# A change to a kernel

A Trainium2 kernel in raw Bass. Each change is traced through the code before it is run; then its result is given, and at the end why.

## The inputs

From the reference program:

~~~python
D_MODEL = 1024
BATCH = 1
SEQ = 256
DEPTH = 2
N_A_LAYERS = DEPTH // 2
N_B_LAYERS = DEPTH - N_A_LAYERS
D_SSM = D_MODEL
SSM_GROUP = 16
N_GROUPS = D_SSM // SSM_GROUP
STATE = 64
N_HEADS = 16
HEAD_DIM = 64
D_ATT = N_HEADS * HEAD_DIM
D_FF = 2816
CONV_W = 3
Q_BLOCK = 128
EPS = 1e-6
DT_MIN = 1e-3
DT_MAX = 1e-1
N_HEADS_A = 16
N_KV_A = 4
HEAD_DIM_A = 64
WINDOW = 128
N_HEADS_B = 8
KEY_DIM_B = 128
VAL_DIM_B = 128
CONV_K = 4
CHUNK = 64
NUM_BUCKETS = 32
MAX_DISTANCE = 128
DN_ALPHA = (2 * DEPTH) ** 0.25
DN_BETA = (8 * DEPTH) ** -0.25
LN_EPS = 1e-5
NORM_EPS = 1e-6
NEG_INF = -1e30
Q_A = N_HEADS_A * HEAD_DIM_A
KV_W = N_KV_A * HEAD_DIM_A
QK_B = N_HEADS_B * KEY_DIM_B
V_B = N_HEADS_B * VAL_DIM_B
CONV_CH = 2 * QK_B + V_B
SPLIT_SIZES = (Q_A, KV_W, KV_W, CONV_CH, N_HEADS_B, N_HEADS_B, V_B, 2 * D_MODEL)
N_IN = sum(SPLIT_SIZES)
SPLIT_POINTS = tuple(int(s) for s in np.cumsum(SPLIT_SIZES)[:-1])
_drawn_inputs = setup_inputs
def setup_inputs(seed=0):
    out = dict(first_inputs(seed))
    for name, value in second_inputs(seed + 1).items():
        if name != "x":
            out[name + "_2"] = value
    return out
def setup_inputs(seed=0):
    import zlib
    import numpy as np
    out = dict(_drawn_inputs(seed))
    spreads = {}
    factors = {'norm_mix': 5.139,
     'norm_ffn': 2.668,
     'norm_kv': 5.112,
     'norm_final': 2.723,
     'ssm_a_re': 8.0,
     'ssm_b_re': 3.231,
     'ssm_b_im': 3.204,
     'ssm_c_re': 3.255,
     'ssm_c_im': 3.207,
     'ffn_conv_b': 7.917,
     'dn_norm_g_2': 6.942,
     'sinks_2': 8.0,
     'rel_bias_2': 3.131}
    for name, (base, spread) in spreads.items():
        noise = np.random.default_rng([zlib.crc32(name.encode()), seed]).standard_normal(out[name].shape)
        drawn = base * np.exp(spread * noise) if base else spread * noise
        out[name] = __import__('jax').numpy.asarray(drawn.astype(out[name].dtype))
    for name, factor in factors.items():
        out[name] = (out[name] * factor).astype(out[name].dtype)
    return out
~~~

## The kernel

This version passes the check below. Parts that the changes do not touch are left out, as marked.

~~~python
import math
from contextlib import ExitStack
import numpy as np
import concourse.bass as bass
from concourse import mybir
F32 = mybir.dt.float32
F32R = mybir.dt.float32r
ALU = mybir.AluOpType
ACT = mybir.ActivationFunctionType
AX_X = mybir.AxisListType.X
P = 128
SEQ = 256
D = 1024
KT = D // P
# ... lines 15 to 23 left out
GROUPS, GH, ST = 64, 16, 64
PAIRS = GROUPS // 2
Q = 4
NC_ = SEQ // Q
A1, A4_, F0, A8_, A16, A32, POWERS = 0, 3, 4, 8, 9, 10, 11
RING = 4
HEADS, HD = 16, 64
# ... lines 31 to 39 left out
PK, PN = 4, 512
RAW, SPL = 2, 3
# ... lines 42 to 50 left out
SIDE = CONV_COLS + 3
# ... lines 52 to 143 left out
def build(nc, T, out):
# ... lines 145 to 147 left out
    with es:
# ... lines 149 to 151 left out
        def sem(name):
            if name not in sems:
                sems[name] = es.enter_context(nc.semaphore(name))
            return sems[name]
# ... lines 156 to 159 left out
        CA = sb("CA", [P, 4, Q, 2, P], F32, s0)
# ... lines 161 to 185 left out
        uT = sb("uT", [P, KT, SEQ], F32, s1)
        Bm = sb("Bm", [P, 2, PAIRS, Q, 32], F32, s1)
        bu = sb("bu", [P, 2, PAIRS, NC_], F32, s1)
        CT = sb("CT", [P, 2, PAIRS, GH], F32, s1)
        Kbd = sb("Kbd", [P, 2, Q, P], F32, s1)
        tmpv = sb("tmpv", [P, 2, 1024], F32, s1)
        Dsel = sb("Dsel", [P, 8, GH], F32, s1)
# ... lines 193 to 204 left out
        stage = uT[:, 0:3, :].rearrange("p a (b c) -> p (a b) c", c=P)
        c_n = gb[:, :, :].rearrange("p r (f d s) -> p r f d s", f=8, d=2)
        by_chunks = Bm[:, 0].rearrange("p k l c -> p (k l c)")[:, 0:2048].rearrange("p (g n) -> p g n", g=4)
        bu_flat = bu[:, :, :, :].rearrange("p r k c -> p (r k c)")
        b_n = bu_flat[:, 3072:4096].rearrange("p (r k h) -> p r k h", r=2, h=GH)
        bdw = bu_flat[:, 1024:1024 + DEPTH * KT * 16].rearrange("p (i k n) -> p i k n", i=DEPTH, n=16)
        bq = bu[:, :, :, :].rearrange("p r k (q c) -> p r k q c", c=8)
        W = cst[:, P:P + POWERS * 4 * PAIRS].rearrange("p (q s k) -> p q s k", s=4, k=PAIRS)
# ... lines 213 to 218 stand in the diff
        u_lags = xn_flat.rearrange("p (k n) -> p k n", n=NC_)
        V1 = xn_flat.rearrange("p (k q r c) -> p r k q c", q=4, r=2, c=8)
        gb_flat = gb[:, :, :].rearrange("p r d -> p (r d)")
        V2 = gb_flat[:, 0:1024].rearrange("p (r k q c) -> p r k q c", r=2, q=2, c=8)
        V3 = gb_flat[:, 1024:1536].rearrange("p (r k c) -> p r k c", r=2, c=NC_ // 8)
        lags = gb_flat[:, 1536:2048].rearrange("p (f l h) -> p f l h", f=8, l=Q)
# ... lines 225 to 294 left out
        use, filled = {}, {}
# ... lines 296 to 413 left out
        def bank_parts(name, j):
            u = place(name, j)
            return [(turn_banks[half] if u is None else acc[(u + half) % 2])[:, :].rearrange("p (n s t) -> p n s t", n=2, s=2) for half in range(2)]
# ... lines 417 to 439 left out
        class Steps:
# ... lines 441 to 445 left out
            def settle(self, but=0):
                self.eng.wait_ge(self.sem, self.n - but)
        def wait_evacuated(eng, u):
            eng.wait_ge(acc_freed[u % 2], u // 2 + 1)
# ... lines 450 to 455 left out
        def _(sp):
            sp.dma_start(pn[:, 0, :], T["ssm_a_re"][0].rearrange("(k a) p -> k (a p)", a=2)).then_inc(sem("ssm_a_in"), 16)
            sp.dma_start(pn[:, 1, :], T["ssm_a_im"][0].rearrange("(k a) p -> k (a p)", a=2)).then_inc(sem("ssm_a_in"), 16)
            sp.dma_start(pn[:, 2, 0:2], T["ssm_log_dt"][0].rearrange("(k a) -> k a", a=2)).then_inc(sem("ssm_a_in"), 16)
# ... lines 460 to 465 stand in the diff
                        sp.dma_start(c_n[:, r, :, dup, :], T[name][0].rearrange("(f q) h p -> (q h) f p", q=8)).then_inc(sem("ssm_c_in"), 16)
                sp.dma_start(cst[:, C_PAIR:], T["const_masks"][:, C_PAIR:]).then_inc(sem("masks_in"), 16)
            def parameters():
                sp.dma_start(bdw[:, :, :, :], T["w_in_2"][:, :, 4608:4624].rearrange("i (k p) n -> p i k n", p=P)).then_inc(sem("bdw_in"), 16)
                sp.dma_start(row[:, :, 0, :], T["a_log_2"].partition_broadcast(P)).then_inc(sem("misc_in"), 16)
                sp.dma_start(row[:, :, 1, :], T["dt_bias_2"].partition_broadcast(P)).then_inc(sem("misc_in"), 16)
                sp.dma_start(snk[:, :, :], T["sinks_2"].partition_broadcast(P)).then_inc(sem("misc_in"), 16)
                sp.dma_start(dng[:, :, :], T["dn_norm_g_2"].partition_broadcast(P)).then_inc(sem("misc_in"), 16)
            for p, (w, index, k0, kt, (c0, c1)) in enumerate(panels):
# ... lines 475 to 478 left out
                    src = src[i]
                src = src[k0 * P:(k0 + kt) * P, :].rearrange("(k p) n -> p k n", p=P)
                if p == 2:
                    input_map()
# ... lines 483 to 489 stand in the diff
                    sp.wait_ge(sem("E_ready"), 4)
                    sp.dma_start(cst[:, P:C_PAIR], T["const_masks"][:, P:C_PAIR]).then_inc(sem("masks_in"), 16)
                slot, half = raw[:, p % RAW, 0:kt, :], PN // 2
                if c1 == c0 + half:
                    sp.dma_start(slot, src[:, :, c0:c0 + PN]).then_inc(raw_loaded[p % RAW], 32)
                else:
                    sp.dma_start(slot[:, :, 0:half], src[:, :, c0:c0 + half]).then_inc(raw_loaded[p % RAW], 16)
                    sp.dma_start(slot[:, :, half:PN], src[:, :, c1:c1 + half]).then_inc(raw_loaded[p % RAW], 16)
            for n in range(2 * TT):
                t, c = n // 2, slice(n % 2 * PN, n % 2 * PN + PN)
                sp.wait_ge(sem("out_ready"), n + 1)
                sp.dma_start(out[0, t * P:t * P + P, c], x[:, t, c]).then_inc(sem("out_stored"), 16)
            sp.wait_ge(sem("out_stored"), 32 * TT)
        @block.gpsimd
        def _(pool):
            step = Steps(pool, "pool_steps")
            tt = nc.gpsimd.tensor_tensor
            ts = nc.gpsimd.tensor_scalar
            def do(ins):
                step(ins)
                step.settle()
            step(nc.gpsimd.memset(nrm[:, 1, :], -0.5))
            nc.gpsimd.memset(Bm[0:ST, :, :, :, GH:32].rearrange("p r k l h -> p (r k l) h"), 0.0).then_inc(sem("Bm_cleared"), 1)
            for i, ((name, n, first),) in enumerate(COLUMN_TILES[2:], 2):
                pool.dma_start(stage[0:n, i, :], rows_of(name)[first:first + n, :]).then_inc(sem("conv_cols_in"), 16)
            step.settle()
            def inverse_root(name):
                for t in range(TT):
                    one = slice(t, t + 1)
                    pool.wait_ge(sem("var_ready"), TT * norms[name] + t + 1)
                    tt(nrm[:, 3, one], nrm[:, 0, one], nrm[:, 1, one], ALU.pow).then_inc(sem("root_ready"), 1)
# ... lines 521 to 527 left out
            for p in range(4):
                pool.wait_ge(panel_used, p + 1)
                pool.sem_inc(lo_ready, 1)
# ... lines 531 to 548 left out
            for i in range(DEPTH):
                inverse_root(f"ln0_{i}")
                for c in range(PORTIONS):
# ... lines 552 to 557 left out
                    tt(biasL[:, hs, :], biasL[:, hs, :], bc(const(C_NEGU), 1, PORTION), ALU.add).then_inc(sem("bias_ready"), 1)
# ... lines 559 to 572 left out
        def _(act):
# ... lines 574 to 582 left out
            def split_hi(p):
                if p >= n_panels:
                    return
                act.wait_ge(raw_loaded[p % RAW], 32 * (p // RAW + 1))
                if p >= SPL:
                    act.wait_ge(panel_used, p - SPL + 1)
                kt = panels[p][3]
                A(w_hi[:, p % SPL, 0:kt, :], raw[:, p % RAW, 0:kt, :], ACT.Copy).then_inc(hi_ready, 1)
# ... lines 591 to 601 left out
            def tsplit(name, gain=None, bias=None, groups=range(4), to=xT):
                to_hi = to[:, :, 0, :]
                for g in groups:
# ... lines 605 to 607 left out
                    if gain is None:
                        A(to_hi[:, 2 * g:2 * g + 2, :], tr, ACT.Copy).then_inc(sem("xhi_ready"), 2)
# ... lines 610 to 617 left out
            def ffn(f):
                def gate(j, u):
# ... lines 620 to 623 left out
                    if j in MERGED:
                        act.wait_ge(panel_used, gemms[f"up{f}"][j][-1] + 1)
                        for half, v in enumerate(bank_parts(f"up{f}", j)):
                            A(folds[:, j % 2, 2 * half:2 * half + 2], v[:, :, 1], ACT.Copy).then_inc(sem("fold_copied"), 1)
# ... lines 628 to 630 left out
                    if f < 2:
# ... lines 632 to 636 left out
                        split_hi(gemms[f"up{f}"][j][-1] + SPL)
# ... lines 638 to 641 left out
                def hidden(j, u):
# ... lines 643 to 646 left out
                    A(hT_hi[:, 2 * j:2 * j + 2, :], hbuf[:, (f * 11 + j) % 2], ACT.Copy).then_inc(sem("hhi_ready"), 1)
# ... lines 648 to 651 left out
            step(A(par[:, 0:2, :], acc[u % 2][:, 0:2 * PAIRS].rearrange("p (q k) -> p q k", q=2), ACT.Copy))
            A(par[:, 2, :], acc[u % 2][:, 2 * PAIRS:3 * PAIRS], ACT.Exp).then_inc(*freed(u))
            step.settle()
            act.sem_inc(sem("par_ready"), 1)
            act.sem_inc(hi_ready, 4)
# ... lines 657 to 662 left out
            A(cols[:, 0, 0:n], acc[u % 2][:, 0:n], ACT.Copy).then_inc(*freed(u))
            wait_evacuated(act, u)
            gain, _ = gain_of("mix0")
            for g in range(4):
                act.wait_ge(sem("first_turned"), g + 1)
                for k in range(2 * g, 2 * g + 2):
                    A(xf[:, k, :], trp[g][:, k % 2 * SEQ:(k % 2 + 1) * SEQ], ACT.Copy, scale=gain[:, k:k + 1]).then_inc(sem("xfull_ready"), 1)
                if g == 1:
                    step.settle()
# ... lines 672 to 676 left out
            for i, parts in enumerate(COLUMN_TILES[1:], 1):
                n = sum(q[1] for q in parts)
                step(A(cols[:, i, 0:n], acc[u % 2][:, i * P:i * P + n], ACT.Copy))
            step.settle()
            A(ftab, acc[u % 2][0:HEADS, 0:P], ACT.Copy).then_inc(*freed(u))
            def ssm_in(j):
                def evacuate(_, u):
                    wait_filled(act, u)
                    of = A4(u).rearrange("p f (c q j) -> p j f q c", c=8, q=8)
                    for at in range(Q):
                        ins = A(uT[:, 4 * j:4 * j + 4, at * NC_:at * NC_ + NC_].rearrange("p f (q c) -> p f q c", c=8), of[:, at], ACT.Copy)
                        if at < Q - 1:
                            step(ins)
# ... lines 690 to 702 stand in the diff
                    A(BT[:, f].rearrange("p k r m -> p (k r m)"), turn_banks[f][:, :], ACT.Copy).then_inc(sem("BT_copied"), 1)
                    return
                u = use["BT"] + f - 2
                wait_filled(act, u)
# ... lines 707 to 715 stand in the diff
                act.wait_ge(sem("CT_turned"), r + 1)
                v = turn_banks[r][:, :].rearrange("p (f k a h) -> p f k a h", f=8, k=4, a=2)
                for a in range(2):
                    rows = slice(a * ST, a * ST + ST)
# ... lines 720 to 725 stand in the diff
            act.wait_ge(sem("bdw_in"), 16)
            A(bdw_hi[:, :, :, :], bdw[:, :, :, :], ACT.Copy).then_inc(sem("bdw_hi_ready"), 1)
            def driven(f):
                act.wait_ge(sem("bu_filled"), f + 1)
                if f == 4:
# ... lines 731 to 745 stand in the diff
            split_hi(5)
            act.wait_ge(sem("K_ready"), 4)
            A(lags.rearrange("p f l h -> p (f l h)"), trp[0][:, :], ACT.Copy).then_inc(sem("lags_ready"), 1)
            act.wait_ge(sem("masks_in"), 16)
            act.wait_ge(sem("lags_ready"), 1)
            def within(h):
# ... lines 752 to 755 left out
                for g in range(8):
                    A(Kbds[h % 2][:, :, :, g * GH:g * GH + GH], lags[:, 2 * h:2 * h + 2], ACT.Copy, scale=const(C_PAIR + g, 1)).then_inc(sem("Kbd_ready"), 1)
            for h in range(4):
                within(h)
            act.wait_ge(sem("ftab_stored"), 16)
            for q in range(4):
# ... lines 762 to 767 stand in the diff
                ins = A(y_gelu[q % 2], y_tiles(2 * q, 2), ACT.Gelu_apprx_tanh)
                if q % 2:
                    ins.then_inc(*freed(use["y"] + q // 2))
                    wait_evacuated(act, use["y"] + q // 2)
                else:
# ... lines 773 to 780 stand in the diff
                wait_filled(act, u)
                A(hbuf[:, j % 2], A2(u)[:, :, PN // 2:PN], ACT.Sigmoid).then_inc(sem("glu_gate"), 1)
            gemm("glu", glu, columns=3)
            act.wait_ge(sem("glu_added"), 2)
            act.wait_ge(sem("first_tokens"), residuals["glu"] + 1)
            u = use["glu"] + 3
            for t in range(TT):
                if t:
                    split_hi(gemms["glu"][3][0] + SPL)
                    wait_filled(act, u)
                A(hbuf[:, 1, t], A2(u)[:, t, PN // 2:PN], ACT.Sigmoid).then_inc(sem("glu_gate"), 1)
            split_hi(gemms["glu"][3][1] + SPL)
            tsplit("ffn0", *gain_of("ffn0"))
            ffn(0)
            tsplit("mix1", *gain_of("mix1"), to=qx)
            def queries(j, u):
                wait_filled(act, u)
                A(qT[:, 4 * j:4 * j + 4, :], A4(u), ACT.Copy, scale=HD ** -0.5).then_inc(*freed(u))
                if j == 0:
                    tsplit("kv", *gain_of("kv"))
            def keys_out(j, u):
                wait_filled(act, u)
                A(kT[:, 4 * j:4 * j + 4, :], A4(u), ACT.Copy).then_inc(*freed(u))
            def values_out(j):
                u = use[f"v{j}"]
                wait_filled(act, u)
                A(vn_[:, :, j * PN:(j + 1) * PN], A2(u), ACT.Copy).then_inc(*freed(u))
            def softplus(half):
                for i in range(4 * half, 4 * half + 4):
                    act.wait_ge(*spot_freed(f"z{i}"))
                    step(A(spS[:, 2 * i:2 * i + 2, :], zS[:, 2 * i:2 * i + 2, :], ACT.Abs))
                step.settle()
                for n in range(2 * half, 2 * half + 2):
                    step(A(spS[:, 4 * n:4 * n + 4, :], spS[:, 4 * n:4 * n + 4, :], ACT.Exp, scale=-1.0))
                step.settle()
                for n in range(2 * half, 2 * half + 2):
# ... lines 817 to 823 left out
            split_hi(gemms["v0"][0][0] + SPL)
            values_out(0)
            split_hi(gemms["v0"][0][1] + SPL)
            softplus(1)
            split_hi(gemms["v1"][0][0] + SPL)
            values_out(1)
            split_hi(gemms["v1"][0][1] + SPL)
            for i in range(8):
                weights(i)
            for j in range(2):
                u = use["oT"] + j
                wait_filled(act, u)
                A(xT_hi[:, 4 * j:4 * j + 4, :], A4(u), ACT.Copy).then_inc(sem("ohi_ready"), 1)
# ... lines 837 to 840 left out
            for i in range(DEPTH):
                ffn(2 + 2 * i)
                tsplit(f"ln0_{i}", *gain_of(f"ln0_{i}"))
                def win(j, u):
                    if j < CONV_COLS:
                        wait_filled(act, u)
                        for n in range(4):
                            c = 4 * j + n
                            A(qkT[:, c, :], A4(u)[:, n], ACT.Copy, scale=cols[:, 4 + i, 3 * CONV_T + c:3 * CONV_T + c + 1]).then_inc(sem("tap4_ready"), 1)
                    elif j < CONV_COLS + 2:
                        wait_filled(act, u)
                        c = 4 * (j - CONV_COLS)
                        A(qaT[:, c:c + 4, :], A4(u), ACT.Copy, scale=HD ** -0.5).then_inc(*freed(u))
                    else:
# ... lines 855 to 859 left out
                        A(va[:, :, :], acc[u % 2][:, 512:1024].rearrange("p (t n) -> p t n", t=TT), ACT.Copy).then_inc(*freed(u))
# ... lines 861 to 893 left out
                A(sm[:, 10:12], trp[1][:, 0:4 * DH].rearrange("p (t q h) -> p q t h", t=TT, h=DH), ACT.Copy).then_inc(sem("logs_ready"), 1)
# ... lines 895 to 902 left out
                def attended(n):
                    u = use[f"oa{i}_{n}"]
                    wait_filled(act, u)
                    A(qaT[:, n, :], acc[u % 2][:, 0:SEQ], ACT.Copy).then_inc(*freed(u))
                def gate_columns(j):
                    for t in range(TT):
                        if j < SIDE + 2:
                            to = sz[:, t, (j - SIDE) * PN:(j - SIDE + 1) * PN]
                        else:
                            g, c = divmod(j - SIDE - 2, 2)
                            to = gates[:, t, g, c * PN:(c + 1) * PN]
                        A(to, trp[2 + t][:, :], ACT.Copy).then_inc(sem("gate_columns"), 1)
# ... lines 915 to 947 left out
                for h in range(2):
                    for n in range(2):
                        wait_evacuated(act, use[f"oa{i}_{4 * h + 2 + n}"])
                    A(xT_hi[:, 4 * h:4 * h + 4, :], qaT[:, 4 * h:4 * h + 4, :], ACT.Copy).then_inc(sem("ahi_ready"), 1)
# ... lines 952 to 954 left out
                for t in range(TT):
                    wait_evacuated(act, use[f"qk{i}"] + 2 * t)
                    wait_evacuated(act, use[f"qk{i}"] + 2 * t + 1)
                    for b in range(2):
                        A(Lc[side(b), t], L[side(b), t, :, side(b)], ACT.Copy).then_inc(sem(f"L_blocks{t}"), 1)
# ... lines 960 to 963 left out
                for lv in range(1, SMALL):
                    for t in range(TT):
                        act.wait_ge(sem(f"Y_filled{t}"), SMALL * i + lv)
                        A(Ys[:, t], small_bank(trp[t]), ACT.Copy).then_inc(sem(f"Y_copied{t}"), 1)
                    if lv == 1:
                        split_hi(gemms[f"brA{i}_0"][0][0] + SPL)
                for t in range(TT):
                    wait_evacuated(act, use[f"Z{i}_{SMALL - 1}_{t}"])
                    for b in range(2):
                        A(U[side(b), t, :, side(b)], UT[side(b), t, 0], ACT.Copy).then_inc(sem(f"U_ready{t}"), 1)
                    act.wait_ge(sem(f"Y_filled{t}"), SMALL * (i + 1))
                    A(Ys[side(1), t], small_bank(trp[t])[side(1)], ACT.Copy).then_inc(sem(f"Y_copied{t}"), 1)
                split_hi(gemms[f"brA{i}_0"][0][1] + SPL)
                def copied(d, to):
                    u = use[f"dl{i}"] + d
                    wait_filled(act, u)
                    A(to, A8(u), ACT.Copy).then_inc(*freed(u))
# ... lines 981 to 1006 left out
        def _(dve):
            step = Steps(dve, "dve_steps")
            V_ = nc.vector
            def do(ins):
                step(ins)
                step.settle()
# ... lines 1013 to 1078 left out
            def tsplit(name, gain=None, bias=None, groups=range(4), to=xT):
                to_hi, to_lo = to[:, :, 0, :], to[:, :, 1, :]
                for g in groups:
# ... lines 1082 to 1084 left out
                    ks = slice(2 * g, 2 * g + 2)
                    if gain is None:
                        V_.tensor_tensor(to_lo[:, ks, :], tr, to_hi[:, ks, :].bitcast(F32), ALU.subtract).then_inc(sem("xlo_ready"), 2)
# ... lines 1088 to 1138 left out
            def ffn(f, to, eps, center=False, scale=None, nat=None):
                def gate(j, u):
                    hn = f * 11 + j
                    h, (g, up) = hbuf[:, hn % 2], up_tiles(f, j)
                    if j in MERGED:
# ... lines 1144 to 1151 left out
                        else:
                            ins.then_inc(*freed(u + 1))
                            dve.wait_ge(sem("gate_folded"), n)
                            dve.sem_inc(*freed(u))
# ... lines 1156 to 1178 left out
                gemm(f"down{f}", add_to_x(f"down{f}", to, eps, center, scale, nat), hold=2)
            tt, ts, stt = V_.tensor_tensor, V_.tensor_scalar, V_.scalar_tensor_tensor
            def pr(i):
                return par[:, i, :]
            V_.memset(Bm[ST:P, :, :, :, 0:GH].rearrange("p r k l h -> p (r k l) h"), 0.0).then_inc(sem("Bm_cleared"), 1)
            for t in range(TT):
# ... lines 1185 to 1188 left out
                if t == 0:
                    dve.wait_ge(sem("par_ready"), 1)
                    wait_evacuated(dve, use["par"])
                    do(tt(par[:, 3:5, :], par[:, 0:2, :], bc(pr(2), 1, 2), ALU.mult))
                    dve.sem_inc(sem("mag_in"), 1)
# ... lines 1194 to 1200 left out
            dve.sem_inc(sem("angle_ready"), 1)
            do(tt(par[:, 7:9, :], par[:, 0:2, :], par[:, 0:2, :], ALU.mult))
            do(tt(pr(9), pr(7), pr(8), ALU.add))
# ... lines 1204 to 1207 left out
            def powers(to, of, n, by):
                t1, t2 = (tmpv[:, i, 0:n * 2 * PAIRS].rearrange("p (n r k) -> p n r k", n=n, r=2) for i in range(2))
                v = W[:, of:of + n]
                step(tt(t1, v[:, :, 0:3:2, :], bc(bc(W[:, by, 0, :], 1, 2), 1, n), ALU.mult))
                do(tt(t2, v[:, :, 2::-2, :], bc(W[:, by, 1:3, :], 1, n), ALU.mult))
                do(tt(W[:, to:to + n, 0:3:2, :], t1, t2, ALU.add))
                negated(to, to + n)
# ... lines 1215 to 1217 left out
            do(tt(W[:, A1, 0:3:2, :], par[:, 10:12, :], bc(pr(5), 1, 2), ALU.mult))
# ... lines 1219 to 1221 left out
            step(tt(pr(4), pr(3), pr(0), ALU.mult))
            step(tt(pr(7), im, pr(1), ALU.mult))
            step(tt(pr(8), im, pr(0), ALU.mult))
            do(tt(pr(2), pr(3), pr(1), ALU.mult))
            step(tt(pr(4), pr(4), pr(7), ALU.add))
            do(tt(pr(8), pr(8), pr(2), ALU.subtract))
            step(tt(W[:, F0, 0, :], pr(4), pr(9), ALU.mult))
            do(tt(W[:, F0, 2, :], pr(8), pr(9), ALU.mult))
# ... lines 1230 to 1234 left out
            wide = [tmpv[:, i, :].rearrange("p (r k h) -> p r k h", r=2, h=GH) for i in range(2)]
            deep = [tmpv[:, i, :].rearrange("p (r l k h) -> p r l k h", r=2, l=Q, h=GH) for i in range(2)]
            def input_rows(g):
                ks = slice(8 * g, 8 * g + 8)
                for r in range(2):
                    step(tt(deep[0][:, r], bc(b_n[:, r, ks], 1, Q), bc(W[:, F0:F0 + Q, 0, ks], 3, GH), ALU.mult))
# ... lines 1241 to 1252 stand in the diff
            powers(A8_, A4_, 1, A4_)
            powers(A16, A8_, 1, A8_)
            powers(A32, A16, 1, A16)
            dve.wait_ge(sem("masks_in"), 16)
            wait_evacuated(dve, use["cols"])
            wait_evacuated(dve, use["ftab"])
# ... lines 1259 to 1264 stand in the diff
                do(tt(CA[:, :, j].rearrange("p q r m -> p r q m"), a, b, ALU.add))
            def advance(to, old, new, power, ks=slice(0, PAIRS)):
                n, c = ks.stop - ks.start, to.shape[-2] * 8
                t1, t2 = (tmpv[:, i, 0:2 * n * c].rearrange("p (r k q c) -> p r k q c", r=2, k=n, c=8) for i in range(2))
                q = c // 8
                for r in range(2 if q > 1 else 1):
                    rs = slice(r, r + 1) if q > 1 else slice(0, 2)
                    shape = [P, rs.stop - rs.start, n, q, 8]
                    step(tt(t1[:, rs], old[:, rs], bc(bc(bc(W[:, power, 0, ks], 1, shape[1]), 3, q), 4, 8), ALU.mult))
                for r in range(2 if q > 1 else 1):
                    rs = slice(r, r + 1) if q > 1 else slice(0, 2)
                    other = old[:, 1 - r:2 - r] if q > 1 else old[:, ::-1]
                    step(tt(t2[:, rs], other, bc(bc(W[:, power, 1:3, ks][:, rs], 3, q), 4, 8), ALU.mult))
                step.settle(2 if q > 1 else 1)
                do(tt(t1, t1, new, ALU.add))
                do(tt(to, t1, t2, ALU.add))
# ... lines 1281 to 1283 left out
            for g in range(4):
                if g < 3:
                    output_rows(g + 1)
                if g == 1:
                    dve.sem_inc(sem("lag_rows_ready"), 1)
                dve.wait_ge(sem("bu_copied"), 2 * (g + 1))
                ks = slice(8 * g, 8 * g + 8)
                if g == 2:
                    dve.sem_inc(sem("CA_ready"), 1)
                advance(V1[:, :, ks], bq[:, :, ks, 0::2], bq[:, :, ks, 1::2], A4_, ks)
            advance(V2, V1[:, :, :, 0::2], V1[:, :, :, 1::2], A8_)
            advance(V3.unsqueeze(3), V2[:, :, :, 0:1], V2[:, :, :, 1:2], A16)
            def output_rest(q):
                dve.wait_ge(sem("yhi_ready"), q + 1)
                ks = slice(2 * q, 2 * q + 2)
                V_.tensor_tensor(xT_lo[:, ks, :], y_gelu[q % 2], xT_hi[:, ks, :].bitcast(F32), ALU.subtract).then_inc(sem("ylo_ready"), 1)
            step(V_.memset(E[:, :, :, 0, 0], 0.0))
            do(V_.tensor_copy(E[:, :, :, 0, 1], V3[:, :, :, 0]))
            t1, t2 = (tmpv[:, i, 0:2 * PAIRS].rearrange("p (r k) -> p r k", r=2) for i in range(2))
            for c in range(2, 8):
                e = E[:, :, :, 0, c - 1]
                step(tt(t1, e, bc(W[:, A32, 0, :], 1, 2), ALU.mult))
                step(tt(t2, e[:, ::-1], W[:, A32, 1:3, :], ALU.mult))
                step.settle(1)
                do(tt(t1, t1, V3[:, :, :, c - 1], ALU.add))
                do(tt(E[:, :, :, 0, c], t1, t2, ALU.add))
            advance(E[:, :, :, 4:5], E[:, :, :, 0:1], V2[:, :, :, 0:1], A16)
            advance(E[:, :, :, 2::4], E[:, :, :, 0::4], V1[:, :, :, 0::2], A8_)
            for g in range(4):
                ks = slice(8 * g, 8 * g + 8)
                advance(E[:, :, ks, 1::2], E[:, :, ks, 0::2], bq[:, :, ks, 0::2], A4_, ks)
                dve.sem_inc(sem("E_ready"), 1)
# ... lines 1316 to 1396 left out
            for i in range(DEPTH):
# ... lines 1398 to 1431 left out
                dve.sem_inc(sem("dt_raw"), 1)
# ... lines 1433 to 1470 left out
                def decays():
# ... lines 1472 to 1485 left out
                    dve.sem_inc(sem("G_ready"), 1)
# ... lines 1487 to 1491 left out
                def decay(q):
# ... lines 1493 to 1497 left out
                    dve.sem_inc(sem("decay_log"), 1)
# ... lines 1499 to 1528 left out
                def scaled_rows(u, to, by):
                    wait_filled(dve, u)
                    V_.tensor_tensor(to, A8(u), bc(by, 2, P), ALU.mult).then_inc(*freed(u))
# ... lines 1532 to 1561 left out
                def scaled_keys(t):
                    dve.wait_ge(sem("keys_turned"), TT * i + t + 1)
                    to, by = (ktl, sm[:, 7, 0]) if t == 0 else (kbg, sm[:, 6, 1])
                    V_.tensor_tensor(to, turn_banks[1][:, :].rearrange("p (h m) -> p h m", m=P), bc(by, 2, P), ALU.mult).then_inc(sem("keys_scaled"), 1)
                for lv in range(1, SMALL):
                    for t in range(TT):
                        u = use[f"Z{i}_{lv}_{t}"]
                        wait_filled(dve, u)
                        if lv == SMALL - 1:
# ... lines 1571 to 1573 left out
                            dve.sem_inc(*freed(u))
# ... lines 1575 to 1588 left out
                for t in range(TT):
# ... lines 1590 to 1593 left out
                    dve.sem_inc(sem(f"U_ready{t}"), 1)
                    dve.sem_inc(*freed(u))
# ... lines 1596 to 1617 left out
                dve.sem_inc(sem("o_raw"), 1)
# ... lines 1619 to 1629 left out
                dve.sem_inc(sem("o_raw"), 1)
# ... lines 1631 to 1666 left out
        def _(pe):
# ... lines 1668 to 1851 left out
            for h in range(2):
                ins = mm(a[h * ST:h * ST + ST, 2 * PAIRS:3 * PAIRS], pn[:, 2, h:h + 1].to_broadcast([PAIRS, ST]), cst[0:PAIRS, C_ID:C_ID + PAIRS],
# ... lines 1854 to 1879 left out
            def inputs(name, between, later=None):
                out = A4(use[name])
                claim(use[name])
                for p in gemms[name][0]:
                    pe.wait_ge(raw_loaded[p % RAW], 32 * (p // RAW + 1))
                    _, _, k0, kt, _ = panels[p]
                    for k in range(kt):
                        pe.wait_ge(sem("xfull_ready"), k0 + k + 1)
# ... lines 1888 to 1894 stand in the diff
                        between()
            def turned_inputs(f):
                a = turn_banks[f] if f < 2 else claim(use["BT"] + f - 2)
                if f % 2 == 0:
                    pe.wait_ge(sem("Bm_ready"), f // 2 + 1)
                for k in range(4):
                    for r in range(2):
                        at = (2 * k + r) * P
                        ins = nc.tensor.transpose(a[:, at:at + P], Bm[:, r, 4 * f + k].rearrange("p l c -> p (l c)"), ident)
                ins.then_inc(*((sem("BT_turned"), 1) if f < 2 else (acc_ready, 1)))
            def driven(f):
# ... lines 1906 to 1912 stand in the diff
                    wait_evacuated(pe, use["BT"] + f - 2)
                o = trp[1 + f % 3][:, :].rearrange("p (k r c) -> p k r c", k=4, r=2)
                for k in range(4):
                    for r in range(2):
                        ins = mm(o[:, k, r], BT[:, f % RING, k, r, :], u_lags[:, 4 * f + k, :], start=k == r == 0, stop=True, skip_group_check=True)
                ins.then_inc(sem("bu_filled"), 1)
            def response(f):
                o = trp[0][:, :].rearrange("p (f l h) -> p f l h", f=8, l=Q)
                for r in range(2):
                    for k in range(4):
                        rows, pair = slice(32 * k, 32 * k + 32), 4 * f + k
                        at = pair % 8 * GH
                        mm(o[rows, f, 0, :], Bm[:, r, pair, 0, :], CT[:, r, pair, :], start=f == r == 0, stop=r == 1, skip_group_check=True)
                        mm(o[rows, f, 1:Q, :], Bm[:, r, pair, 0, :], CA[:, pair // 8, 0:Q - 1, r, at:at + GH], start=False, stop=r == 1, skip_group_check=True)
            def two_turned():
                turned_inputs(0)
# ... lines 1929 to 1940 stand in the diff
                driven(2 * g + 1)
            pe.wait_ge(sem("lag_rows_ready"), 1)
            for f in range(8):
                response(f)
            pe.wait_ge(sem("Dsel_ready"), 1)
            o = trp[0][:, :].rearrange("p (f l h) -> p f l h", f=8, l=Q)
            for f in range(8):
                for k in range(4):
                    rows = slice(32 * k, 32 * k + 32)
                    ins = mm(o[rows, f, 0, :], ident[:, rows], Dsel[:, f, :], start=False, stop=True, skip_group_check=True)
                    if f == 7:
                        ins.then_inc(sem("K_ready"), 1)
            wait_evacuated(pe, use["ssm_in0"])
            wait_evacuated(pe, use["ssm_in1"])
            pe.wait_ge(sem("bu_copied"), 8)
            keep_warm(8)
            for f in range(8):
                if f % 4 == 0:
                    claim(use["y"] + f // 4)
                y = y_tiles(f)[:, 0].rearrange("p (c q j) -> p j q c", q=8, j=Q)
                at = uT[:, f, :].rearrange("p (j q c) -> p j q c", j=Q, c=8)
                pe.wait_ge(sem("Kbd_ready"), 8 * (f // 2 + 1))
                for j in range(Q):
                    ins = mm(y[:, j:Q], Kbds[f // 2 % 2][:, f % 2, j, :], at[:, 0:Q - j], start=j == 0 and f % 2 == 0, stop=False, skip_group_check=True)
                ins.then_inc(sem("within_done"), 1)
            def outputs_by_chunk(g):
# ... lines 1967 to 1969 left out
                o = turn_banks[g % 2][:, :].rearrange("p (a n h) -> p a n h", a=2, h=GH)[:, :, 0:4 * Q].rearrange("p a (j k) h -> p a j k h", k=4)
                for k in range(4):
                    for r in range(2):
                        for a in range(2):
                            for f in range(2):
                                rows, at = slice(a * ST, a * ST + ST), f * 64 + k * GH
                                ins = mm(o[f * NC_:f * NC_ + NC_, a, :, k, :], E[rows, r, 8 * g + 4 * f + k], CA[rows, g, :, r, at:at + GH],
# ... lines 1977 to 1979 left out
            def outputs_by_channel(g):
                pe.wait_ge(sem("chunks_copied"), g + 1)
                y = y_tiles(2 * g, 2).rearrange("p f (c q j) -> p f q c j", q=8, j=Q)
                for j in range(Q):
                    ins = mm(y[:, :, :, :, j], by_chunks[:, g, j * P:j * P + P], ident, start=False, stop=j == Q - 1, skip_group_check=True)
                ins.then_inc(sem("across_done"), 1)
            def gated_inputs(q):
# ... lines 1987 to 1989 left out
                ks = (2 * q, 2 * q + 1)
                def products(tokens_of, w, first=False, last=False):
                    for k in ks:
# ... lines 1993 to 2038 left out
            def scores(i):
                a = claim_spot(f"z{i}")
                for h in range(2):
                    rows = slice(HD * h, HD * h + HD)
# ... lines 2043 to 2079 left out
            for i in range(DEPTH):
# ... lines 2081 to 2110 left out
                def scores(n):
                    u = use[f"s{i}_{n}"]
                    a = claim(u)
                    for h in range(2):
                        rows = slice(HD * h, HD * h + HD)
# ... lines 2116 to 2126 left out
                def attend(n):
# ... lines 2128 to 2130 left out
                    for h in range(2):
                        rows = slice(HD * h, HD * h + HD)
# ... lines 2133 to 2149 left out
                def decay(q):
                    a = claim(use[f"decay{i}_{q}"])
                    rows = slice(32 * q, 32 * q + 32)
# ... lines 2153 to 2185 left out
                def branch_a(half, t):
                    p = gemms[f"brA{i}_0"][0][half]
                    pe.wait_ge(lo_ready, p + 1)
                    pe.wait_ge(sem("alo_ready"), 2 * i + half + 1)
# ... lines 2190 to 2199 left out
                def rows(u, src):
# ... lines 2201 to 2317 left out
                for t in range(TT):
                    pe.wait_ge(sem(f"U_ready{t}"), 3 * (i + 1))
# ... lines 2320 to 2364 left out
~~~

## The check

Each version is built for the chip and then run in the instruction-level simulator with its race detector on. The run must end, and the outputs must be finite and agree with the reference within bounds. A version can fail by a data race, a semaphore race, a deadlock, NaN or inf, wrong values, a read of memory that it has not written, or a refusal by the build. The simulator fills memory that was never written with NaN and refuses most reads of bytes that still belong to an earlier tile.

## Change 1, to the kernel above

~~~diff
--- before.py
+++ after.py
@@ -213,6 +213,9 @@
         tb_flat = tb[:, :, :].rearrange("p a t -> p (a t)")
         Kbds = [Kbd, CT[:, :, :, :].rearrange("p r k h -> p (r k h)").rearrange("p (f j c) -> p f j c", f=2, j=Q)]
         y_gelu = [tb[:, :, :], Kbd[:, 0].rearrange("p j c -> p (j c)").rearrange("p (k t) -> p k t", k=2)]
+        CA_flat = CA[:, :, :, :, :].rearrange("p q j r m -> p q (j r m)")
+        Kbd_flat = Kbd[:, :, :, :].rearrange("p f j c -> p (f j c)")
+        bm_sums = [CA_flat[:, 2], CA_flat[:, 3], Kbd_flat, Kbd_flat]
         par = tb_flat[:, 0:12 * PAIRS].rearrange("p (q k) -> p q k", k=PAIRS)
         ftab = tb_flat[0:HEADS, 12 * PAIRS:12 * PAIRS + P]
         xn_flat = xn[:, :, :].rearrange("p t d -> p (t d)")
@@ -460,6 +463,14 @@
             def input_map():
                 for r, name in enumerate(("ssm_b_re", "ssm_b_im")):
                     sp.dma_start(b_n[:, r, :, :], T[name][0].rearrange("(k a) p h -> (a p) k h", a=2)).then_inc(sem("ssm_b_in"), 16)
+            def token_lags(half):
+                wait_evacuated(sp, use[f"ssm_in{half}"])
+                fs = slice(4 * half, 4 * half + 4)
+                for k in range(4):
+                    for lag in range(Q):
+                        to = u_lags[32 * lag:32 * lag + 32, 16 * half + k:16 * half + 16:4, :]
+                        of = uT[32 * k:32 * k + 32, fs, (Q - 1 - lag) * NC_:(Q - lag) * NC_]
+                        sp.dma_start(to, of).then_inc(sem(f"U_ready{half}"), 16)
             def output_map():
                 for r, name in enumerate(("ssm_c_re", "ssm_c_im")):
                     for dup in range(2):
@@ -483,7 +494,10 @@
                 if p == 3:
                     output_map()
                 if p == 4:
+                    token_lags(0)
                     parameters()
+                if p == 6:
+                    token_lags(1)
                 if p >= RAW:
                     sp.wait_ge(lo_ready, p - RAW + 1)
                 if p == gemms["up0"][0][0] + 6:
@@ -690,13 +704,15 @@
                     ins.then_inc(*freed(u))
                     step.settle()
                 return evacuate
-            def token_lags(half, ks):
-                fs = slice(4 * half, 4 * half + 4)
-                for k in ks:
-                    for lag in range(Q):
-                        to = u_lags[32 * lag:32 * lag + 32, 16 * half + k:16 * half + 16:4, :]
-                        of = uT[32 * k:32 * k + 32, fs, (Q - 1 - lag) * NC_:(Q - lag) * NC_]
-                        A(to, of, ACT.Copy).then_inc(sem("U_ready"), 1)
+            def place_inputs(g):
+                act.wait_ge(sem("Bm_summed"), g + 1)
+                v = bm_sums[g].rearrange("p (r l k h) -> p r l k h", r=2, l=Q, h=GH)
+                for r in range(2):
+                    for a in range(2):
+                        rows = slice(a * ST, a * ST + ST)
+                        step(A(Bm[rows, r, 8 * g:8 * g + 8, :, a * GH:a * GH + GH].rearrange("p k l h -> p l k h"), v[rows, r], ACT.Copy))
+                step.settle()
+                act.sem_inc(sem("Bm_ready"), 1)
             def turned_inputs(f):
                 if f < 2:
                     act.wait_ge(sem("BT_turned"), f + 1)
@@ -707,9 +723,10 @@
                 if f >= RING:
                     act.wait_ge(sem("bu_filled"), f - RING + 1)
                 A(BT[:, f % RING].rearrange("p k r m -> p (k r m)"), acc[u % 2][:, :], ACT.Copy).then_inc(*freed(u))
+            place_inputs(0)
             ssm_in(0)(0, use["ssm_in0"])
-            wait_evacuated(act, use["ssm_in0"])
-            token_lags(0, range(4))
+            place_inputs(1)
+            place_inputs(2)
             for f in range(2):
                 turned_inputs(f)
             for r in range(2):
@@ -720,6 +737,7 @@
                     step(A(CT[rows, r].rearrange("p (f k) h -> p f k h", f=8), v[rows, :, :, a, :], ACT.Copy, scale=-1.0 if r else 1.0))
                 step.settle()
             act.sem_inc(sem("CT_ready"), 1)
+            place_inputs(3)
             ssm_in(1)(0, use["ssm_in1"])
             wait_evacuated(act, use["ftab"])
             act.dma_start(ftab_d, bc(ftab, 1, P)).then_inc(sem("ftab_stored"), 16)
@@ -731,15 +749,14 @@
                     act.wait_ge(sem("Bm_ready"), 4)
                     act.wait_ge(sem("bdw_ready"), 1)
                 A(bu[:, :, 4 * f:4 * f + 4, :], trp[1 + f % 3][:, :].rearrange("p (k r c) -> p r k c", k=4, r=2), ACT.Copy).then_inc(sem("bu_copied"), 1)
-            wait_evacuated(act, use["ssm_in1"])
+            for f in range(2):
+                driven(f)
+            for f in range(2, 6):
+                turned_inputs(f)
             for f in range(2, 4):
+                driven(f)
+            for f in range(6, 8):
                 turned_inputs(f)
-            for f in range(4):
-                token_lags(1, range(f, f + 1))
-                driven(f)
-                if f % 2:
-                    turned_inputs(f + 3)
-                    turned_inputs(f + 4)
             for f in range(4, 8):
                 driven(f)
             split_hi(4)
@@ -762,6 +779,8 @@
                 act.wait_ge(sem("chunks_filled"), 4 * (q + 1))
                 of = turn_banks[q % 2][:, :].rearrange("p (a n h) -> p a n h", a=2, h=GH)[:, :, 0:4 * Q]
                 A(by_chunks[:, q].rearrange("p (n a h) -> p a n h", a=2, h=GH), of, ACT.Copy).then_inc(sem("chunks_copied"), 1)
+                if q == 3:
+                    split_hi(6)
                 if q >= 2:
                     act.wait_ge(sem("ylo_ready"), q - 1)
                 act.wait_ge(sem("across_done"), q + 1)
@@ -773,8 +792,6 @@
                     step(ins)
                     step.settle()
                 A(xT_hi[:, 2 * q:2 * q + 2, :], y_gelu[q % 2], ACT.Copy).then_inc(sem("yhi_ready"), 1)
-                if q == 2:
-                    split_hi(6)
             def glu(j, u):
                 if j >= 2:
                     act.wait_ge(sem("glu_added"), j - 1)
@@ -1241,12 +1258,10 @@
                 for r in range(2):
                     step(tt(deep[1][:, r], bc(b_n[:, 1 - r, ks], 1, Q), bc(W[:, F0:F0 + Q, 1 + r, ks], 3, GH), ALU.mult))
                 step.settle()
-                for r in range(2):
-                    for a in range(2):
-                        rows = slice(a * ST, a * ST + ST)
-                        step(tt(Bm[rows, r, ks, :, a * GH:a * GH + GH].rearrange("p k l h -> p l k h"), deep[0][rows, r], deep[1][rows, r], ALU.add))
-                step.settle()
-                dve.sem_inc(sem("Bm_ready"), 1)
+                if g == 3:
+                    dve.wait_ge(sem("Bm_ready"), 3)
+                do(tt(bm_sums[g], tmpv[:, 0, :], tmpv[:, 1, :], ALU.add))
+                dve.sem_inc(sem("Bm_summed"), 1)
             dve.wait_ge(sem("Bm_cleared"), 2)
             for g in range(4):
                 input_rows(g)
@@ -1259,6 +1274,8 @@
             tt(Dsel[:, :, :], bc(const(C_SAME, GH), 1, 8), bc(cols[:, 0, 40:48], 2, GH), ALU.mult).then_inc(sem("Dsel_ready"), 1)
             dve.wait_ge(sem("CT_ready"), 1)
             def output_rows(j):
+                if j == 0:
+                    dve.wait_ge(sem("Bm_ready"), 2)
                 step(tt(wide[0], CT[:, :, :, :], bc(bc(W[:, A1 + j, 0, :], 1, 2), 3, GH), ALU.mult))
                 do(tt(wide[1], CT[:, ::-1], bc(W[:, A1 + j, 2:4, :], 3, GH), ALU.mult))
                 a, b = (v.rearrange("p r (q k) h -> p r q (k h)", q=4) for v in wide)
@@ -1888,7 +1905,7 @@
                         for n in range(4):
                             ins = mm(out[:, n], raw[:, p % RAW, k, n * P:n * P + P], xf[:, k0 + k, :], start=k0 + k == 0 and n % 2 == 0,
                                      stop=k0 + k == KT - 1, skip_group_check=True)
-                        if later and k0 and k == kt - 2:
+                        if later and k0 and k == 0:
                             later()
                     ins.then_inc(panel_used, 1)
                     if k0 == 0:
@@ -1906,7 +1923,7 @@
                 if f >= 3:
                     pe.wait_ge(sem("bu_copied"), f - 2)
                 if f % 4 == 0:
-                    pe.wait_ge(sem("U_ready"), 16 * (f // 4 + 1))
+                    pe.wait_ge(sem(f"U_ready{f // 4}"), 256)
                 if f < 2:
                     pe.wait_ge(sem("BT_copied"), f + 1)
                 else:
@@ -1929,12 +1946,15 @@
                 turned_inputs(1)
             inputs("ssm_in0", other_columns)
             inputs("ssm_in1", two_turned, output_columns)
-            for g in range(4):
+            pe.wait_ge(sem("CT_ready"), 1)
+            driven(0)
+            driven(1)
+            for f in range(2, 4):
+                turned_inputs(f)
+            for g in range(1, 4):
                 if g < 3:
                     turned_inputs(2 * g + 2)
                     turned_inputs(2 * g + 3)
-                if g == 0:
-                    pe.wait_ge(sem("CT_ready"), 1)
                 if g == 2:
                     keep_warm(10, trp[0])
                 driven(2 * g)
~~~

### Trace

1. The diff, in order.
 - Views: `CA_flat` [P,4,1024], `Kbd_flat` [P,1024], `bm_sums` = CA[:,2], CA[:,3], Kbd, Kbd.
 - SP: new `token_lags(half)`, 16 SBUF-to-SBUF DMAs uT to u_lags, `U_ready{half}`; called at p == 4 and p == 6.
 - ACT: old `token_lags` and two `wait_evacuated(act, ...)` go; `place_inputs(g)` copies `bm_sums[g]` into Bm and raises `Bm_ready`; the order of `driven`/`turned_inputs` changes; `split_hi(6)` moves.
 - DVE: `input_rows` writes `bm_sums[g]`, raises `Bm_summed`; g == 3 waits `Bm_ready` 3; `output_rows(0)` waits `Bm_ready` 2.
 - PE: `later()` at k == 0; `driven` waits `U_ready{f//4}` 256; driven/turned order changes.

2. Shapes of the sums. CA[:,q] is Q*2*P = 4*2*128 = 1024 elements; Kbd is 2*4*128 = 1024; `tmpv[:, 0, :]` is 1024. `deep` is (r l k h) = 2*4*8*16 = 1024, and `v` in `place_inputs` splits the same way, r=2, l=4, k=8, h=16. Source `v[rows, r]` is [64,4,8,16]; destination `Bm[rows, r, 8g:8g+8, :, a*GH..]` turned to p l k h is [64,4,8,16]. Start partitions are 0 and 64, three free dims. The values equal the removed adds.

3. Are the scratch buffers overwritten early? g=0 fills CA[:,2], g=1 CA[:,3], g=2 Kbd, g=3 Kbd again. Before g=3, `dve.wait_ge(sem("Bm_ready"), 3)` requires three `place_inputs`, each ending in `step.settle()` and then `sem_inc`, so the Kbd read is over. `output_rows(j)` writes `CA[:, :, j]`, all four q; DVE has already seen `Bm_ready` 3 by then, and j == 0 waits 2 besides. The next printed Kbd writer is ACT `within(0)`, behind the settle of `place_inputs(3)`. Printed lines show no other early user of CA or Kbd; addresses are in omitted lines.

4. Bm clears. Zeroed halves are [0:64, 16:32] and [64:128, 0:16]; the placed halves are the complement. PE reads both after `Bm_ready`. The chain is `Bm_cleared` 2 to DVE, `Bm_summed` to ACT, `Bm_ready` to PE, so both clears are covered.

5. Does DVE/ACT lock? ACT: place 0 (Bm_summed 1), ssm_in0, place 1, place 2, BT 0 and 1, CT, place 3, ssm_in1. DVE: rows 0,1,2 free; row 3 needs `Bm_ready` 3, which ACT gives before CT. `CT_ready` is waited by DVE after all rows. ACT's CT needs PE `output_columns`, which runs inside ssm_in1's second panel. PE's `two_turned` earlier needs `Bm_ready` 1 only (f//2+1 with f=0). If `output_columns` waits `BT_copied`, ACT gives that before `CT_turned`. The chain has no cycle.

6. `later()` at k0=4, k=0: panel 3 is loaded, and SP issued `output_map()` at p == 3 ahead of that load. The call sits between matmuls of one open group, as it did at k=2; its own body is omitted.

7. SP progress. Panels 2 and 3 need `lo_ready` 1 and 2, which Pool raises from `panel_used`. Before panel 4, SP waits for ssm_in0's evacuation; that needs DVE row 0, whose b_n came at p == 2. Panel 5 needs `lo_ready` 4, so panel_used 4, the end of ssm_in1. At p == 6 the wait is ssm_in1's evacuation by ACT, after place 3. ACT later needs `bdw_in`, issued at p == 4 after `token_lags(0)`; it comes. Panel 6 itself then needs `lo_ready` 5, after `split_hi(4)`, which follows driven(7); driven(4) needs `U_ready1`, issued already. No cycle.

8. Counts. Four k times four lags = 16 DMAs per half, 16 each: 256, and the halves have separate semaphores. A partial sum cannot meet 256, which respects the Trainium skill's DMA page: only the full increment means that the data landed.

9. DMA operands. `to` is 32 partitions, slice 16*half+k : 16*half+16 : 4 = 4 entries, 64 elements; `of` is 32 partitions, 4, 64. For lag 3, k 3: partitions 96:128 from 96:128, columns 0:64. Partition dim leads, runs are 256 bytes. uT is F32; xn's declaration is omitted, though its V1 view serves F32 vector arithmetic, so a cast is not shown.

10. Is u_lags free when SP writes it? xn was read by the first transposes; ACT waited `first_turned` up to 4 before evacuating ssm_in0, and SP waits on that evacuation. V1 aliases xn with the same pair stride of 64: V1 for pairs 8g..8g+7 is written after `bu_copied` 2(g+1), hence after driven 2g and 2g+1, behind both `U_ready` as needed. Half 1 writes pairs 16..31 only, disjoint from V1 at g=0,1.

11. Is uT whole when SP reads it? ACT writes four pieces; three carry step increments, and only the fourth carries `freed(u)`; the settle follows. The old code had ACT settle first. Now SP sees only the fourth completion. The Trainium skill's PSUM page calls ScalarE's queue strict FIFO, yet queue order alone is about issue. Does the code rely on completion order? `step.settle(1)` in `advance` takes count n-1 as the first instruction's completion, and the acc tile of ssm_in0 was handed to PE's BT claim through this same `freed` increment while the first three pieces also read it. Both rest on in-order completion of one engine. On those lines the fourth increment covers all four writes. This is the thinnest ordering of the change.

12. ssm_in1 writes uT[:,4:8] while half 0's DMAs read uT[:,0:4]: disjoint. PE's later uT reads are unchanged.

13. PE/ACT order. PE: driven 0,1; turned 2,3; turned 4,5; driven 2,3; turned 6,7; driven 4..7. ACT: driven 0,1; turned 2..5; driven 2,3; turned 6,7; driven 4..7. The same sequence. PE turned 2 and 3 claim after ssm_in0/1; turned 4 and 5 after ACT copies 2 and 3. ACT copy 4 waits `bu_filled` 1, copy 5 waits 2, copies 6 and 7 wait 3 and 4, all already issued by PE. PE driven(3) waits `bu_copied` 1, driven(4) 2. `Bm_ready` 4 for turned 6 is set by place 3. Claims stay in numeric order.

14. b_n (bu r=1, k 16..31) is overwritten by driven(4) on; `Bm_ready` 4 covers its readers. bdw stays behind `bdw_ready`.

15. `split_hi(6)` now runs at q == 3 after `chunks_filled` 16. It needs panel_used 4 and raw panel 6, both independent of q=3. Would PE need panel 6 before `outputs_by_chunk(3)`? With K=1024 in panels of four k-tiles, `gated_inputs(q)` at ks 2q, 2q+1 fits panels 4 and 5; its body is omitted, but nothing printed asks for panel 6 sooner.

16. No fault is established. The riskiest new access is SP's read of uT behind `acc_freed` alone, closed by in-order ScalarE completion that the code uses elsewhere. Forecast: it should pass, with a data race there as the main alternative.

Verdict before the run: it passes the check (chance of passing: 77 in 100).

### Result

The version passed the check.

## Why change 1 passed

A near version failed with a semaphore race:

~~~text
SemaphoreRace: SP (I-97) increments semaphore 112:U_ready from 256 to 272 and is not ordered after PE (I-7006)'s wait for it >= 256, which can be met by SP (I-69) (incremented it to 16), SP (I-70) (incremented it to 32), SP (I-71) (incremented it to 48), SP (I-72) (incremented it to 64), SP (I-73) (incremented it to 80), SP (I-74) (incremented it to 96), SP (I-75) (incremented it to 112), SP (I-76) (incremented it to 128), SP (I-77) (incremented it to 144), SP (I-78) (incremented it to 160), SP (I-79) (incremented it to 176), SP (I-80) (incremented it to 192), SP (I-81) (incremented it to 208), SP (I-82) (incremented it to 224), SP (I-83) (incremented it to 240), SP (I-84) (incremented it to [cut]
~~~

From that version to this one:

~~~diff
--- before.py
+++ after.py
@@ -471,5 +471,5 @@
                         to = u_lags[32 * lag:32 * lag + 32, 16 * half + k:16 * half + 16:4, :]
                         of = uT[32 * k:32 * k + 32, fs, (Q - 1 - lag) * NC_:(Q - lag) * NC_]
-                        sp.dma_start(to, of).then_inc(sem("U_ready"), 16)
+                        sp.dma_start(to, of).then_inc(sem(f"U_ready{half}"), 16)
             def output_map():
                 for r, name in enumerate(("ssm_c_re", "ssm_c_im")):
@@ -1924,5 +1924,5 @@
                     pe.wait_ge(sem("bu_copied"), f - 2)
                 if f % 4 == 0:
-                    pe.wait_ge(sem("U_ready"), 256 * (f // 4 + 1))
+                    pe.wait_ge(sem(f"U_ready{f // 4}"), 256)
                 if f < 2:
                     pe.wait_ge(sem("BT_copied"), f + 1)
~~~

The place most easily broken is the handoff of the lag copies from SP's DMAs to PE. `token_lags` now issues 16 DMAs per half, each adding 16, so a half contributes 256. In the passing version each half has its own name, `sem(f"U_ready{half}")`, and PE waits `pe.wait_ge(sem(f"U_ready{f // 4}"), 256)`. Each wait therefore asks for the whole of its half's DMA increments, and no increment of the other half can arrive beside it.

The near version put both halves on `U_ready`, with waits at 256 and 512. Its message names SP (I-97) raising the count from 256 to 272, not ordered after PE's wait for 256. SP issues half 1 after ssm_in1's evacuation; no printed line makes it follow PE's wait in `driven(0)` or the completions of half 0. So half-1 completions could fill a count meant for half 0. The Trainium skill's DMA page describes this hazard: with two DMAs in flight on one semaphore, later completions can satisfy an earlier wait while data is missing.

The kernel before the change also shared one `U_ready`, but its increments of 1 came from ACT copies on one engine, in order, not from DMAs that finish independently.

The deciding rule, that a wait for one batch must not be reachable with increments of a second batch in place of the first's, comes from the message; the skill page supports it.

The trace in hindsight. Step 8 decided it: 16 × 16 = 256 per half, "the halves have separate semaphores".

Step 15's "It needs panel_used 4" is right: `RAW, SPL = 2, 3`, so `split_hi` waits `panel_used` p - SPL + 1 = 6 - 3 + 1 = 4, the end of ssm_in1.

Step 11 leaned on `settle(1)` and on the reuse of a freed bank as analogies. The clean run settles for the checker that the fourth increment covers the three earlier uT writes; it says nothing further about the chip.

Steps 3, 6, 9 and 15 rested partly on left-out addresses, bodies or declarations.

To carry over. When engine copies become DMAs issued in two batches, check that no wait for the first batch shares a semaphore with a second batch that nothing orders after that wait or after the first batch's completions; a semaphore per batch, waited at its full count, keeps them apart.
